# A change to a kernel

A Trainium2 kernel in Tile for eight cores. Each change is traced through the code before it is run; then its result is given, and at the end why.

## The inputs

From the reference program:

~~~python
D_MODEL = 1024
BATCH = 1
SEQ = 512
DEPTH = 2
N_MEM = 256
N_MIXERS = 2
N_GLA = (DEPTH + 1) // 2
N_CONV = DEPTH // 2
GLA_HEADS = 4
GLA_DK = 128
GLA_DV = 256
GLA_QK = GLA_HEADS * GLA_DK
GLA_V = GLA_HEADS * GLA_DV
GLA_GATE_RANK = 16
GLA_GATE_NORM = 16.0
GLA_CHUNK = 64
CONV_CH = D_MODEL
CONV_WIDTH = 31
MEM_HEADS = 4
MEM_DH = 128
MEM_W = MEM_HEADS * MEM_DH
D_FF = 2816
ALPHA = (2 * DEPTH) ** 0.25
BETA = (8 * DEPTH) ** -0.25
LN_EPS = 1e-5
RMS_EPS = 1e-6
GLA_IN = 2 * GLA_QK + 2 * GLA_V + GLA_GATE_RANK + MEM_W
GLA_OUT_IN = GLA_V + MEM_W
CONV_IN = 2 * CONV_CH + MEM_W
CONV_OUT_IN = CONV_CH + MEM_W
kernel_name = "hybrid_gla_conformer_deepnorm_memory"
_drawn_inputs = setup_float32
def setup_float32(seed: int = 0) -> dict:
    key = jax.random.key(0)
    ks = jax.random.split(key, 20)
    nrm = lambda k, shape, s: jax.random.normal(k, shape, jnp.float32) * s
    return {
        "x": nrm(ks[0], (BATCH, SEQ, D_MODEL), 1.0),
        "mem": nrm(ks[1], (BATCH, N_MEM, D_MODEL), 1.0),
        "ln_g": 1.0 + nrm(ks[2], (DEPTH, 3, D_MODEL), 0.01),
        "ln_b": nrm(ks[3], (DEPTH, 3, D_MODEL), 0.01),
        "ffn1_w_gu": nrm(ks[4], (DEPTH, D_MODEL, 2 * D_FF), D_MODEL ** -0.5),
        "ffn1_w_down": nrm(ks[5], (DEPTH, D_FF, D_MODEL), BETA * D_FF ** -0.5),
        "ffn2_w_gu": nrm(ks[6], (DEPTH, D_MODEL, 2 * D_FF), D_MODEL ** -0.5),
        "ffn2_w_down": nrm(ks[7], (DEPTH, D_FF, D_MODEL), BETA * D_FF ** -0.5),
        "mem_w_kv": nrm(ks[8], (DEPTH, D_MODEL, 2 * MEM_W), D_MODEL ** -0.5),
        "gla_w_in": nrm(ks[9], (N_GLA, D_MODEL, GLA_IN), D_MODEL ** -0.5),
        "gla_w_gate2": nrm(ks[10], (N_GLA, GLA_GATE_RANK, GLA_QK), GLA_GATE_RANK ** -0.5),
        "gla_b_gate": nrm(ks[11], (N_GLA, GLA_QK), 0.01),
        "gla_g_onorm": 1.0 + nrm(ks[12], (N_GLA, GLA_DV), 0.01),
        "gla_w_out": nrm(ks[13], (N_GLA, GLA_OUT_IN, D_MODEL), BETA * GLA_OUT_IN ** -0.5),
        "conv_w_in": nrm(ks[14], (N_CONV, D_MODEL, CONV_IN), D_MODEL ** -0.5),
        "conv_w_dw": nrm(ks[15], (N_CONV, CONV_WIDTH, CONV_CH), CONV_WIDTH ** -0.5),
        "conv_b_dw": nrm(ks[16], (N_CONV, CONV_CH), 0.01),
        "conv_ln_g": 1.0 + nrm(ks[17], (N_CONV, CONV_CH), 0.01),
        "conv_ln_b": nrm(ks[18], (N_CONV, CONV_CH), 0.01),
        "conv_w_out": nrm(ks[19], (N_CONV, CONV_OUT_IN, D_MODEL), BETA * CONV_OUT_IN ** -0.5),
    }
def setup_float32(seed=0):
    import zlib
    import numpy as np
    out = dict(_drawn_inputs(seed))
    spreads = {}
    factors = {'gla_w_gate2': 3.108,
     'gla_b_gate': 24.252,
     'gla_g_onorm': 55.629,
     'conv_b_dw': 8.0,
     'conv_ln_g': 53.668,
     'conv_ln_b': 54.165,
     'mem': 3.328,
     'mem_w_kv': 3.24}
    for name, (base, spread) in spreads.items():
        noise = np.random.default_rng([zlib.crc32(name.encode()), seed]).standard_normal(out[name].shape)
        drawn = base * np.exp(spread * noise) if base else spread * noise
        out[name] = __import__('jax').numpy.asarray(drawn.astype(out[name].dtype))
    for name, factor in factors.items():
        out[name] = (out[name] * factor).astype(out[name].dtype)
    return out
def setup_inputs():
    return {k: jnp.asarray(v).astype(jnp.bfloat16) for k, v in setup_float32(0).items()}
~~~

## The kernel

This version passes the check below. Parts that the changes do not touch are left out, as marked.

~~~python
from concourse import mybir
import concourse.bass as bass
BF = mybir.dt.bfloat16
F32 = mybir.dt.float32
I32 = mybir.dt.int32
ALU = mybir.AluOpType
ACT = mybir.ActivationFunctionType
GROUPS = [list(range(8))]
D = 1024
KC = 8
NH = 2
T = 256
J = 32
FF = 352
FW = (128, 128, 96)
ALPHA = 4.0 ** 0.25
LN_EPS = 1e-5
# ... lines 18 to 23 stand in the diff
        "ffn2_w_down": (None, ALL, None),
        "mem_w_kv": (None, None, ALL),
        "gla_w_gate2": (None, None, ("core_a", "core_b")),
# ... lines 27 to 31 left out
class Kernel:
    def __init__(self, tc, ins, outs):
        self.tc, self.nc, self.ins, self.outs = tc, tc.nc, ins, outs
# ... lines 35 to 50 stand in the diff
        dn = self.wff.tile([128, 3, D], BF, name=f"{name}dn{l}", tag="dn")
        src = ins[f"{name}_w_gu"][l].rearrange("(c p) (two f) -> p c two f", p=128, two=2)
# ... lines 53 to 70 stand in the diff
        w = self.wmix.tile([128, 4, KC, 128], BF, name="gla_in")
        self.load_cols(w[:, 0], src, (pid >> 1) * 128, 128)
        self.load_cols(w[:, 1], src, (pid >> 1) * 128 + 512, 128)
        self.load_cols(w[:, 2], src, pid * 128 + 1024, 128)
        self.load_cols(w[:, 3], src, pid * 128 + 2048, 128)
        self.gla_in = w
    def load_qm(self, l):
        nc, ins = self.nc, self.ins
        src = ins["gla_w_in" if l == 0 else "conv_w_in"][0].rearrange("(c p) n -> p c n", p=128)
# ... lines 80 to 92 stand in the diff
        w = self.setup.tile([128, 2, KC, 128], BF, name="conv_in", tag="m_in")
        self.load_cols(w[:, 0], src, self.pid * 128, 128)
        self.load_cols(w[:, 1], src, self.pid * 128 + 1024, 128)
        self.conv_in = w
# ... lines 97 to 101 left out
        for _ in range(2):
# ... lines 103 to 114 left out
        st = self.bank(f"{name}_st", tag="ln")
# ... lines 116 to 136 left out
    def residual_norm(self, h, ps, l, i):
        nc = self.nc
        name = f"ln{l}{i}{h}"
        z = self.ztmp.tile([128, KC, J], F32, name=f"{name}_z", tag="z")
        nc.vector.scalar_tensor_tensor(out=z[:], in0=self.xo[h], scalar=ALPHA,
                                       in1=ps.rearrange("p (c j) -> p c j", j=J),
                                       op0=ALU.mult, op1=ALU.add)
# ... lines 144 to 171 stand in the diff
            a, b = pss[j][0][0:w], pss[j][1][0:w]
            th = self.hpool.tile([128, T], F32, name=f"{name}_th", tag="th")
            nc.scalar.activation(out=th[0:w], in_=a, func=ACT.Tanh, scale=0.5)
            u = self.hpool.tile([128, T], F32, name=f"{name}_u", tag="u")
            nc.vector.scalar_tensor_tensor(out=u[0:w], in0=th[0:w], scalar=1.0, in1=a,
# ... lines 177 to 201 stand in the diff
                c = 2 * c2 + cc
                for k in range(3):
                    w = FW[k]
                    nc.tensor.matmul(ps[:, cc * T:(cc + 1) * T], lhsT=dn[0:w, k, c * 128:(c + 1) * 128],
                                     rhs=hid[0:w, k], start=k == 0, stop=k == 2)
            dst = ysrc[:, :, 2 * c2:2 * c2 + 2, :]
            src = ps[:].rearrange("p (c s j) -> p s c j", c=2, j=J)
            if c2 % 2 == 0:
# ... lines 210 to 231 stand in the diff
            for c in range(KC):
                nc.tensor.transpose(pt[:, c * 128:(c + 1) * 128], m_in[:, a, c * 128:(c + 1) * 128], self.ident[:])
            nc.vector.tensor_copy(mt[:, :, a * 128:(a + 1) * 128], pt[:].rearrange("p (c t) -> p c t", c=KC))
        own = self.setup.tile([128, 2, 256], BF, name="kv_own", tag="kv_own")
        ps = self.bank("kv_ps")
        for l in range(2):
            for c in range(KC):
# ... lines 239 to 247 stand in the diff
            pt = self.bank(f"v_ps{l}", BF)
            ptv = pt[:].rearrange("p (k h d) -> p k h d", k=2, h=4)
            for k in range(2):
                for hd in range(4):
# ... lines 252 to 257 stand in the diff
        xo = self.xo[h]
        ps = self.bank(f"{name}_q", tag="mm")
        for hd in range(4):
            for c in range(KC):
                nc.tensor.matmul(ps[:, hd * J:(hd + 1) * J], lhsT=wqm[:, c, hd * 128:(hd + 1) * 128], rhs=xo[:, c],
# ... lines 263 to 268 stand in the diff
                             start=True, stop=True, tile_position=(0, hd * J))
        scale = 128 ** -0.5
        mx = self.at.tile([128, 1], F32, name=f"{name}_mx", tag="mamx")
        nc.vector.tensor_reduce(out=mx[:], in_=sc[:, 0:256], axis=mybir.AxisListType.X, op=ALU.max)
        nb = self.at.tile([128, 1], F32, name=f"{name}_nb", tag="manb")
        nc.vector.tensor_scalar(out=nb[:], in0=mx[:], scalar1=-scale, scalar2=None, op0=ALU.mult)
        p = self.at.tile([128, 256], F32, name=f"{name}_p", tag="map")
        sm = self.at.tile([128, 1], F32, name=f"{name}_sm", tag="masm")
        nc.scalar.activation(out=p[:], in_=sc[:, 0:256], func=ACT.Exp, bias=nb[:], scale=scale, accum_out=sm[:])
        rs = self.at.tile([128, 1], F32, name=f"{name}_rs", tag="mars")
# ... lines 279 to 302 stand in the diff
        wat = self.setup.tile([16, D], BF, name="wat", tag="mt")
        nc.vector.tensor_copy(wat[:], pt[0:16, :])
        wg = self.wmix.tile([128, KC, 128], BF, name="wg")
        for s in range(2):
            ps = self.bank(f"wg_ps{s}")
# ... lines 308 to 312 left out
        self.wg = wg
        mask = self.const.tile([128, 128], BF, name="att_mask")
# ... lines 315 to 318 left out
        self.mask = mask
# ... lines 320 to 324 left out
        self.vm = self.const.tile([128, 2, 2, 128], BF, name="vm")
        nc.gpsimd.memset(self.vm[:], 0.0)
        self.state = self.const.tile([128, 128], F32, name="state")
    def gla_mix(self, h):
        nc = self.nc
        xr = self.xr[h]
# ... lines 331 to 360 stand in the diff
        e1 = g.tile([128, T], F32, name=f"{name}_e1", tag="g3")
# ... lines 362 to 374 stand in the diff
        ke = g.tile([128, T], BF, name=f"{name}_ke", tag="gke")
        nc.vector.tensor_tensor(out=ke[:], in0=ps_qk[:, T:2 * T], in1=e2[:], op=ALU.mult)
        kd = g.tile([128, T], BF, name=f"{name}_kd", tag="gkd")
        last = e1[:].rearrange("p (n t) -> p n t", t=64)[:, :, 63:64]
# ... lines 379 to 400 stand in the diff
        for n in range(4):
            if h == 0 and n == 0:
# ... lines 403 to 405 left out
            nc.vector.tensor_copy(s[:], self.state[:])
            sb[n] = s
# ... lines 408 to 413 stand in the diff
                             skip_group_check=True)
            for n in (2 * i, 2 * i + 1):
# ... lines 416 to 436 stand in the diff
        ps = self.bank(f"{name}_ms", tag="ln")
        sqv = sq[:].rearrange("p (hd e) j -> p e hd j", e=2)
        for e in range(2):
            nc.tensor.matmul(ps[:, 0:4 * J], lhsT=self.rms_w[:], rhs=sqv[:, e], start=e == 0, stop=e == 1)
        v = g.tile([128, 4 * J], F32, name=f"{name}_v", tag="ov")
        nc.vector.tensor_scalar(out=v[:], in0=ps[:, 0:4 * J], scalar1=RMS_EPS, scalar2=None, op0=ALU.add)
        y = g.tile([128, 8, J], F32, name=f"{name}_og", tag="oy")
        nc.vector.tensor_tensor(out=y[:], in0=o, in1=gs, op=ALU.mult)
        rs = self.rsqrt_newton(v[:], 4 * J, name)
        rb = rs[:].rearrange("p (hd j) -> p hd j", j=J)
# ... lines 447 to 466 stand in the diff
        name = f"cv{h}"
        w = self.conv_in
        ps = self.bank(f"{name}_ag")
        for s in (1, 0):
# ... lines 471 to 494 stand in the diff
        n2 = self.ztmp.tile([128, KC, J], F32, name=f"{name}_n", tag="z")
        self.layer_norm(got[:], zz, self.cg_half, self.cb_half, n2[:], name)
# ... lines 497 to 502 stand in the diff
        for c in range(KC):
# ... lines 504 to 510 stand in the diff
        src = self.ins["x"][0].rearrange("(a p) d -> p a d", p=128)
        for a in range(4):
# ... lines 513 to 519 stand in the diff
                nc.tensor.transpose(pt[:, c * 128:(c + 1) * 128], self.x_in[:, 2 * h + i, c * 128:(c + 1) * 128],
# ... lines 521 to 531 stand in the diff
        self.xo[h] = xo[:]
    def constants(self):
        nc = self.nc
        from concourse.masks import make_identity
        self.ident = self.const.tile([128, 128], BF, name="ident")
        make_identity(nc, self.ident[:])
        self.quarter = self.const.tile([128, 128], BF, name="quarter")
        nc.vector.tensor_scalar(out=self.quarter[:], in0=self.ident[:], scalar1=0.25, scalar2=None, op0=ALU.mult)
        self.mean_w = self.const.tile([128, 128], BF, name="mean_w")
# ... lines 541 to 557 stand in the diff
        nc.vector.tensor_copy(vec[:], pt[:, 0:128])
        half = self.const.tile([128, 20], F32, name="vec_half")
        nc.vector.tensor_scalar(out=half[:], in0=vec[:, 96:116], scalar1=0.5, scalar2=None, op0=ALU.mult)
# ... lines 561 to 563 left out
        self.cg_half, self.cb_half, self.g_half = half[:, 0:8], half[:, 8:16], half[:, 18:19]
        self.b_gate, self.nb_gate, self.b_dw = vec[:, 112:113], neg[:], vec[:, 113:114]
# ... lines 566 to 584 stand in the diff
            self.wff = pool("wff", 2)
            self.setup = pool("setup", 1)
            self.small, self.ztmp = pool("small", 4), pool("ztmp", 2)
            self.xpool, self.hpool = pool("xpool", 2), pool("hpool", 2)
            self.ex, self.at, self.gtmp = pool("ex", 2), pool("at", 1), pool("gtmp", 1)
# ... lines 590 to 645 stand in the diff
~~~

## The check

Each version is built for the chip and then run in the instruction-level simulator with its race detector on. The run must end, and the outputs must be finite and agree with the reference within bounds. A version can fail by a data race, a semaphore race, a deadlock, NaN or inf, wrong values, a read of memory that it has not written, or a refusal by the build. The simulator fills memory that was never written with NaN and refuses most reads of bytes that still belong to an earlier tile. Tile gives a tile its slot at its first write; tiles of one tag take their slots in the order in which the code first writes them, while other ready work may be reordered; a deadlock over slots is found when the kernel is built.

## Change 1, to the kernel above

~~~diff
--- before.py
+++ after.py
@@ -18,6 +18,8 @@
 RMS_EPS = 1e-6
 RSQRT_MAGIC = float(0x5F3759DF)
 ALL = ("core_a", "core_b", "hbm")
+IN_FLIGHT = 4
+N_SEMS = 25
 def input_shard_spec():
     return {
         "ffn1_w_down": (None, ALL, None),
@@ -35,16 +37,40 @@
     def bank(self, name, dtype=F32, tag="mm"):
         n = 512 if dtype == F32 else 1024
         return (self.psA if tag == "mm" else self.psB).tile([128, n], dtype, name=name, tag=tag)
-    def exchange(self, dst, src, **pattern):
-        tc = self.tc
-        with tc.collective(replica_groups=GROUPS, shared_outs=[dst], sems=1) as cc:
-            (recv,) = cc.sems
-            inc = cc.remote_dma_broadcast_einops(dst, src, remote_sem=recv, **pattern)
-            cc.wait_inc(recv, inc, acquire=[dst])
+    def open_exchanges(self):
+        xt, ex = self.xt, self.const
+        self.xr_bufs = [[xt.tile([128, 8, KC, J], BF, name=f"xr{h}{k}") for k in range(2)] for h in range(NH)]
+        self.xr_turn = [0] * NH
+        self.yr_bufs = [xt.tile([128, 8, KC * J], BF, name=f"yr{h}") for h in range(NH)]
+        self.gdst = [xt.tile([128, 8, 2, J], BF, name=f"gdst{h}") for h in range(NH)]
+        self.cdst = [xt.tile([128, 8, J], BF, name=f"cdst{h}") for h in range(NH)]
+        self.kv = xt.tile([128, 8, 2, 256], BF, name="kv")
+        outs = [t for p in self.xr_bufs for t in p] + self.yr_bufs + self.gdst + self.cdst + [self.kv]
+        self.ctx = self.tc.collective(replica_groups=GROUPS, shared_outs=[t[:] for t in outs], sems=N_SEMS)
+        self.cc = self.ctx.__enter__()
+        self.sent = 0
+    def next_xr(self, h):
+        self.xr_turn[h] ^= 1
+        return self.xr_bufs[h][self.xr_turn[h]]
+    def send(self, dst, src, **pattern):
+        recv = self.cc.sems[self.sent]
+        inc = self.cc.remote_dma_broadcast_einops(dst, src, remote_sem=recv, **pattern)
+        self.cc.wait_inc(recv, inc, acquire=[dst])
+        if self.sent == 0:
+            self.ctx.__exit__(None, None, None)
+        self.sent += 1
     def allgather(self, dst, src):
-        self.exchange(dst, src, repeat="R p f -> S p R f")
+        self.send(dst, src, repeat="R p f -> S p R f")
     def alltoall(self, dst, src):
-        self.exchange(dst, src, rearrange="R p S f -> S p R f")
+        self.send(dst, src, rearrange="R p S f -> S p R f")
+    def load(self, out, in_):
+        d = self.nc.sync.dma_start(out=out, in_=in_)
+        if len(self.loads) >= IN_FLIGHT:
+            self.tc.add_manual_dep(
+                d.ins, self.loads[-IN_FLIGHT].ins.name,
+                mybir.DependencyInfo(mybir.DependencyClass.Sync, mybir.DependencyReason.DATA), reason="load pacing")
+        self.loads.append(d)
+        return d
     def load_ffn(self, name, l, by_chunk=False):
         nc, ins = self.nc, self.ins
         gu = self.wff.tile([128, KC, 2, FF], BF, name=f"{name}gu{l}", tag="gu")
@@ -53,18 +79,18 @@
         cols = self.pid * FF
         if by_chunk:
             for c in range(KC):
-                nc.sync.dma_start(out=gu[:, c], in_=src[:, c, :, bass.ds(cols, FF)])
+                self.load(out=gu[:, c], in_=src[:, c, :, bass.ds(cols, FF)])
         else:
             for s in range(2):
                 for ab in range(2):
-                    nc.sync.dma_start(out=gu[:, 4 * s:4 * s + 4, ab],
+                    self.load(out=gu[:, 4 * s:4 * s + 4, ab],
                                       in_=src[:, 4 * s:4 * s + 4, ab, bass.ds(cols, FF)])
         wd = ins[f"{name}_w_down"][l]
         for k in range(3):
-            nc.sync.dma_start(out=dn[0:FW[k], k], in_=wd[k * 128:k * 128 + FW[k]])
+            self.load(out=dn[0:FW[k], k], in_=wd[k * 128:k * 128 + FW[k]])
         return gu, dn
     def load_cols(self, tile_ap, src, col, width):
-        self.nc.sync.dma_start(out=tile_ap, in_=src[:, :, bass.ds(col, width)])
+        self.load(out=tile_ap, in_=src[:, :, bass.ds(col, width)])
     def load_gla(self):
         nc, ins, pid = self.nc, self.ins, self.pid
         src = ins["gla_w_in"][0].rearrange("(c p) n -> p c n", p=128)
@@ -80,13 +106,13 @@
         c0 = 3088 if l == 0 else 2048
         w = (self.wmix if l == 0 else self.setup).tile([128, KC, 512], BF, name=f"wqm{l}", tag="wqm0" if l == 0 else "x_in")
         for s in range(2):
-            nc.sync.dma_start(out=w[:, 4 * s:4 * s + 4], in_=src[:, 4 * s:4 * s + 4, c0:c0 + 512])
+            self.load(out=w[:, 4 * s:4 * s + 4], in_=src[:, 4 * s:4 * s + 4, c0:c0 + 512])
         return w
     def load_out(self, l):
         src = self.ins["gla_w_out" if l == 0 else "conv_w_out"][0].rearrange("(k p) d -> p k d", p=128)
         w = self.wout.tile([128, 12, D], BF, name=f"wout{l}", tag="wout")
         for k in (8, 10, 0, 2, 4, 6):
-            self.nc.sync.dma_start(out=w[:, k:k + 2], in_=src[:, k:k + 2])
+            self.load(out=w[:, k:k + 2], in_=src[:, k:k + 2])
         return w
     def load_conv(self):
         src = self.ins["conv_w_in"][0].rearrange("(c p) n -> p c n", p=128)
@@ -144,28 +170,36 @@
         zz = self.ztmp.tile([128, KC, 2, J], BF, name=f"{name}_zz", tag="zz")
         nc.scalar.activation(out=zz[:, :, 1], in_=z[:], func=ACT.Square)
         nc.vector.tensor_copy(zz[:, :, 0], z[:])
+        yield
+        last = (l, i) == (1, 2)
         xb = self.xpool.tile([128, KC, J], BF, name=f"{name}_x", tag=f"xb{h}")
+        if not last:
+            xr = self.next_xr(h)
         k = (l * 3 + i) * KC
         self.layer_norm(z[:], zz, self.vec[:, k:k + KC], self.vec[:, 48 + k:48 + k + KC], xb[:], name)
         self.xo[h] = xb[:]
-        if (l, i) == (1, 2):
-            return self.store(h)
-        xr = self.xpool.tile([128, 8, KC, J], BF, name=f"{name}_xr", tag=f"xr{h}")
-        self.allgather(xr[:].rearrange("p r c j -> p r (c j)"), xb[:].rearrange("p c j -> p (c j)"))
-        self.xr[h] = xr
-    def gate_up(self, h, gu, name, chunk_outer):
-        nc = self.nc
+        if last:
+            self.store(h)
+        else:
+            self.allgather(xr[:].rearrange("p r c j -> p r (c j)"), xb[:].rearrange("p c j -> p (c j)"))
+            self.xr[h] = xr
+        yield
+    def ffn(self, h, weights, l, i, chunk_outer=False):
+        nc = self.nc
+        gu, dn = weights
+        name = f"f{l}{i}{h}"
         xr = self.xr[h]
-        if chunk_outer:
-            pss = [[self.bank(f"{name}_gu{j}{ab}")[:, 0:T] for ab in range(2)] for j in range(3)]
-        else:
-            banks = [self.bank(f"{name}_gu{j}") for j in range(3)]
-            pss = [[p[:, ab * T:(ab + 1) * T] for ab in range(2)] for p in banks]
         hid = self.hpool.tile([128, 3, T], BF, name=f"{name}_h", tag="hid")
+        pss = [[None, None] for _ in range(3)]
+        def bank(j, ab):
+            if chunk_outer:
+                pss[j][ab] = self.bank(f"{name}_gu{j}{ab}")[:, 0:T]
+            elif ab == 0:
+                p = self.bank(f"{name}_gu{j}")
+                pss[j] = [p[:, 0:T], p[:, T:2 * T]]
         def mm(j, ab, c):
             w = FW[j]
-            nc.tensor.matmul(pss[j][ab][0:w],
-                             lhsT=gu[:, c, ab, j * 128:j * 128 + w], rhs=xr[:, :, c, :],
+            nc.tensor.matmul(pss[j][ab][0:w], lhsT=gu[:, c, ab, j * 128:j * 128 + w], rhs=xr[:, :, c, :],
                              start=c == 0, stop=c == KC - 1)
         def act(j):
             w = FW[j]
@@ -177,25 +211,28 @@
                                            op0=ALU.add, op1=ALU.mult)
             nc.vector.tensor_tensor(out=hid[0:w, j], in0=u[0:w], in1=b, op=ALU.mult)
         if chunk_outer:
+            for j in range(3):
+                for ab in range(2):
+                    bank(j, ab)
             for c in range(KC):
                 for j in range(3):
                     for ab in range(2):
                         mm(j, ab, c)
             for j in range(3):
                 act(j)
+            for _ in range(6):
+                yield
         else:
             for j in range(3):
                 for ab in range(2):
+                    bank(j, ab)
                     for c in range(KC):
                         mm(j, ab, c)
-                act(j)
-        return hid
-    def ffn(self, h, weights, l, i, chunk_outer=False):
-        nc = self.nc
-        gu, dn = weights
-        name = f"f{l}{i}{h}"
-        hid = self.gate_up(h, gu, name, chunk_outer)
+                    if ab == 1:
+                        act(j)
+                    yield
         ysrc = self.ex.tile([128, 8, KC, J], BF, name=f"{name}_ys", tag="ysrc")
+        yr = self.yr_bufs[h]
         for c2 in range(4):
             ps = self.bank(f"{name}_y{c2}")
             for cc in range(2):
@@ -210,22 +247,28 @@
                 nc.scalar.copy(out=dst, in_=src)
             else:
                 nc.vector.tensor_copy(dst, src)
-        yr = self.ex.tile([128, 8, KC * J], BF, name=f"{name}_yr", tag="yr")
-        self.alltoall(yr[:], ysrc[:].rearrange("p s c j -> p s (c j)"))
-        return yr
-    def ffn_norm(self, h, yr, l, i):
-        nc = self.nc
+            if c2 == 3:
+                self.alltoall(yr[:], ysrc[:].rearrange("p s c j -> p s (c j)"))
+            yield
+        self.yr[h] = yr
+    def ffn_norm(self, h, l, i):
+        nc = self.nc
+        yr = self.yr[h]
         ps = self.bank(f"fs{l}{i}{h}", tag="ln")
         for r in range(8):
             nc.tensor.matmul(ps[:, 0:KC * J], lhsT=self.quarter[:], rhs=yr[:, r], start=r == 0, stop=r == 7)
-        self.residual_norm(h, ps[:, 0:KC * J], l, i)
-    def mem_kv(self):
-        nc, ins = self.nc, self.ins
+        yield from self.residual_norm(h, ps[:, 0:KC * J], l, i)
+    def load_mem(self):
+        ins = self.ins
         wkv = self.wmix.tile([128, 2, KC, 128], BF, name="wkv")
         for l in range(2):
-            nc.sync.dma_start(out=wkv[:, l], in_=ins["mem_w_kv"][l].rearrange("(c p) n -> p c n", p=128))
+            self.load(out=wkv[:, l], in_=ins["mem_w_kv"][l].rearrange("(c p) n -> p c n", p=128))
         m_in = self.setup.tile([128, 2, D], BF, name="m_in", tag="m_in")
-        nc.sync.dma_start(out=m_in[:], in_=ins["mem"][0].rearrange("(a p) d -> p a d", p=128))
+        self.load(out=m_in[:], in_=ins["mem"][0].rearrange("(a p) d -> p a d", p=128))
+        self.wkv, self.m_in = wkv, m_in
+    def mem_kv(self):
+        nc = self.nc
+        wkv, m_in = self.wkv, self.m_in
         mt = self.setup.tile([128, KC, 256], BF, name="mt", tag="mt")
         for a in range(2):
             pt = self.bank(f"mt_ps{a}", BF)
@@ -239,9 +282,9 @@
                 nc.tensor.matmul(ps[:, l * 256:(l + 1) * 256], lhsT=wkv[:, l, c], rhs=mt[:, c],
                                  start=c == 0, stop=c == KC - 1)
         nc.scalar.copy(out=own[:], in_=ps[:].rearrange("p (l m) -> p l m", l=2))
-        kv = self.wmix.tile([128, 8, 2, 256], BF, name="kv")
+        kv = self.kv
         self.allgather(kv[:].rearrange("p r l m -> p r (l m)"), own[:].rearrange("p l m -> p (l m)"))
-        self.kv = kv
+        yield
         self.v = []
         for l in range(2):
             v = self.wmix.tile([128, 2, 4, 128], BF, name=f"v{l}")
@@ -252,6 +295,7 @@
                     nc.tensor.transpose(ptv[:, k, hd], kv[:, 4 + hd, l, k * 128:(k + 1) * 128], self.ident[:])
             nc.vector.tensor_copy(v[:], ptv)
             self.v.append(v)
+        yield
     def mem_attention(self, h, wqm, l, cat):
         nc = self.nc
         name = f"ma{l}{h}"
@@ -263,6 +307,7 @@
                                  start=c == 0, stop=c == KC - 1)
         q = self.at.tile([128, 4, J], BF, name=f"{name}_qs", tag="maq")
         nc.vector.tensor_copy(q[:], ps[:, 0:128].rearrange("p (h j) -> p h j", h=4))
+        yield
         sc = self.bank(f"{name}_s", tag="mm")
         for hd in range(4):
             nc.tensor.matmul(sc[hd * J:(hd + 1) * J, 0:256], lhsT=q[:, hd], rhs=self.kv[:, hd, l],
@@ -279,24 +324,27 @@
         nc.vector.reciprocal(out=rs[:], in_=sm[:])
         pn = self.at.tile([128, 256], BF, name=f"{name}_pn", tag="mapn")
         nc.vector.tensor_scalar(out=pn[:], in0=p[:], scalar1=rs[:], scalar2=None, op0=ALU.mult)
+        yield
         pt = self.bank(f"{name}_pt", BF, tag="mm")
         for k in range(2):
             nc.tensor.transpose(pt[:, k * 128:(k + 1) * 128], pn[:, k * 128:(k + 1) * 128], self.ident[:])
         pts = self.at.tile([128, 2, 128], BF, name=f"{name}_pts", tag="mapts")
         nc.vector.tensor_copy(pts[:], pt[:, 0:256].rearrange("p (k t) -> p k t", k=2))
+        yield
         o = self.bank(f"{name}_o", tag="mm")
         for hd in range(4):
             for k in range(2):
                 nc.tensor.matmul(o[:, hd * J:(hd + 1) * J], lhsT=self.v[l][:, k, hd],
                                  rhs=pts[:, k, hd * J:(hd + 1) * J], start=k == 0, stop=k == 1)
         nc.vector.tensor_copy(cat[:, 8:12], o[:, 0:128].rearrange("p (h j) -> p h j", h=4))
+        yield
     def gla_prep(self):
         nc, ins = self.nc, self.ins
         src = ins["gla_w_in"][0].rearrange("(c p) n -> p c n", p=128)
         wa = self.setup.tile([128, KC, 16], BF, name="wa", tag="wa")
-        nc.sync.dma_start(out=wa[:], in_=src[:, :, 3072:3088])
+        self.load(out=wa[:], in_=src[:, :, 3072:3088])
         w2 = self.setup.tile([16, 128], BF, name="w2", tag="w2")
-        nc.sync.dma_start(out=w2[:], in_=ins["gla_w_gate2"][0])
+        self.load(out=w2[:], in_=ins["gla_w_gate2"][0])
         pt = self.bank("wa_ps", BF)
         for c in range(KC):
             nc.tensor.transpose(pt[0:16, c * 128:(c + 1) * 128], wa[:, c], self.ident[:])
@@ -331,30 +379,22 @@
         name = f"gla{h}"
         g = self.gtmp
         w = self.gla_in
+        def project(ps, lhs):
+            for c in range(KC):
+                nc.tensor.matmul(ps, lhsT=lhs(c), rhs=xr[:, :, c, :], start=c == 0, stop=c == KC - 1)
         ps_g = self.bank(f"{name}_g")
-        for c in range(KC):
-            nc.tensor.matmul(ps_g[:, 0:T], lhsT=self.wg[:, c], rhs=xr[:, :, c, :], start=c == 0, stop=c == KC - 1)
-        ps_qk = self.bank(f"{name}_qk")
-        for s in range(2):
-            for c in range(KC):
-                nc.tensor.matmul(ps_qk[:, s * T:(s + 1) * T], lhsT=w[:, s, c], rhs=xr[:, :, c, :],
-                                 start=c == 0, stop=c == KC - 1)
-        ps_v = self.bank(f"{name}_v")
-        for c in range(KC):
-            nc.tensor.matmul(ps_v[:, 0:T], lhsT=w[:, 2, c], rhs=xr[:, :, c, :], start=c == 0, stop=c == KC - 1)
-        ps_r = self.bank(f"{name}_r")
-        for c in range(KC):
-            nc.tensor.matmul(ps_r[:, 0:T], lhsT=w[:, 3, c], rhs=xr[:, :, c, :], start=c == 0, stop=c == KC - 1)
+        project(ps_g[:, 0:T], lambda c: self.wg[:, c])
         ab = g.tile([128, T], F32, name=f"{name}_ab", tag="g0")
         nc.scalar.activation(out=ab[:], in_=ps_g[:, 0:T], func=ACT.Abs, bias=self.b_gate)
-        rl = g.tile([128, T], F32, name=f"{name}_rl", tag="g1")
-        nc.scalar.activation(out=rl[:], in_=ps_g[:, 0:T], func=ACT.Relu, bias=self.nb_gate, scale=-1.0)
         em = g.tile([128, T], F32, name=f"{name}_em", tag="g2")
         nc.scalar.activation(out=em[:], in_=ab[:], func=ACT.Exp, scale=-1.0)
         ln = g.tile([128, T], F32, name=f"{name}_ln", tag="g0")
         nc.scalar.activation(out=ln[:], in_=em[:], func=ACT.Ln, bias=1.0)
+        rl = g.tile([128, T], F32, name=f"{name}_rl", tag="g1")
+        nc.vector.tensor_scalar(out=rl[:], in0=ps_g[:, 0:T], scalar1=self.b_gate, scalar2=0.0,
+                                op0=ALU.add, op1=ALU.min)
         nl = g.tile([128, T], F32, name=f"{name}_nl", tag="g2")
-        nc.vector.tensor_tensor(out=nl[:], in0=rl[:], in1=ln[:], op=ALU.add)
+        nc.vector.tensor_tensor(out=nl[:], in0=ln[:], in1=rl[:], op=ALU.subtract)
         cs = g.tile([128, T], F32, name=f"{name}_cs", tag="g1")
         nc.vector.tensor_tensor_scan(out=cs[:], data0=self.keep[:], data1=nl[:], initial=0.0,
                                      op0=ALU.mult, op1=ALU.add)
@@ -362,13 +402,11 @@
         nc.scalar.activation(out=e1[:], in_=cs[:], func=ACT.Exp, scale=-1.0 / 16)
         e2 = g.tile([128, T], F32, name=f"{name}_e2", tag="g4")
         nc.scalar.activation(out=e2[:], in_=cs[:], func=ACT.Exp, scale=1.0 / 16)
-        vt = g.tile([128, T], BF, name=f"{name}_vt", tag="gvt")
-        nc.scalar.copy(out=vt[:], in_=ps_v[:, 0:T])
-        pv = self.bank(f"{name}_pv", BF)
-        for i in range(2):
-            nc.tensor.transpose(pv[:, i * 128:(i + 1) * 128], vt[:, i * 128:(i + 1) * 128], self.ident[:])
-        v = g.tile([128, 2, 128], BF, name=f"{name}_vs", tag="gv")
-        nc.scalar.copy(out=v[:], in_=pv[:, 0:256].rearrange("p (i d) -> p i d", i=2))
+        yield
+        ps_qk = self.bank(f"{name}_qk")
+        project(ps_qk[:, 0:T], lambda c: w[:, 0, c])
+        yield
+        project(ps_qk[:, T:2 * T], lambda c: w[:, 1, c])
         qe = g.tile([128, T], BF, name=f"{name}_qe", tag="gqe")
         nc.vector.scalar_tensor_tensor(out=qe[:], in0=ps_qk[:, 0:T], scalar=128 ** -0.5, in1=e1[:],
                                        op0=ALU.mult, op1=ALU.mult)
@@ -379,22 +417,46 @@
         nc.vector.tensor_tensor(out=kd[:].rearrange("p (n t) -> p n t", t=64),
                                 in0=ke[:].rearrange("p (n t) -> p n t", t=64),
                                 in1=last.to_broadcast([128, T // 64, 64]), op=ALU.mult)
+        yield
+        ps_v = self.bank(f"{name}_v")
+        project(ps_v[:, 0:T], lambda c: w[:, 2, c])
+        vt = g.tile([128, T], BF, name=f"{name}_vt", tag="gvt")
+        nc.vector.tensor_copy(vt[:], ps_v[:, 0:T])
+        yield
+        src = self.ex.tile([128, 8, 2, J], BF, name=f"{name}_src", tag="gsrc")
+        dst = self.gdst[h]
+        ps_r = self.bank(f"{name}_r")
+        project(ps_r[:, 0:T], lambda c: w[:, 3, c])
+        th = g.tile([128, T], F32, name=f"{name}_th", tag="g5")
+        nc.scalar.activation(out=th[:], in_=ps_r[:, 0:T], func=ACT.Tanh, scale=0.5)
+        tg = g.tile([128, T], F32, name=f"{name}_tg", tag="g6")
+        nc.vector.tensor_scalar(out=tg[:], in0=th[:], scalar1=1.0, scalar2=self.g_half, op0=ALU.add, op1=ALU.mult)
+        nc.vector.tensor_tensor(out=src[:, :, 1], in0=tg[:].rearrange("p (s j) -> p s j", j=J),
+                                in1=ps_r[:, 0:T].rearrange("p (s j) -> p s j", j=J), op=ALU.mult)
+        yield
+        pv = self.bank(f"{name}_pv", BF)
+        for i in range(2):
+            nc.tensor.transpose(pv[:, i * 128:(i + 1) * 128], vt[:, i * 128:(i + 1) * 128], self.ident[:])
+        v = g.tile([128, 2, 128], BF, name=f"{name}_vs", tag="gv")
+        nc.vector.tensor_copy(v[:], pv[:, 0:256].rearrange("p (i d) -> p i d", i=2))
+        vm = self.vm
+        for e in range(2):
+            nc.vector.tensor_copy(vm[64 * e:64 * e + 64, :, e], v[64 * e:64 * e + 64])
+        yield
         ps_a = self.bank(f"{name}_a")
         for i in range(2):
             nc.tensor.matmul(ps_a[:, i * 128:(i + 1) * 128], lhsT=ke[:, i * 128:(i + 1) * 128],
                              rhs=qe[:, i * 128:(i + 1) * 128], start=True, stop=True)
-        at = g.tile([128, 2, 128], BF, name=f"{name}_at", tag="gat")
-        nc.vector.tensor_tensor(out=at[:], in0=ps_a[:, 0:256].rearrange("p (i t) -> p i t", i=2),
-                                in1=self.mask[:].unsqueeze(1).to_broadcast([128, 2, 128]), op=ALU.mult)
         pt = self.bank(f"{name}_kt", BF)
         for i in range(2):
             nc.tensor.transpose(pt[:, i * 128:(i + 1) * 128], kd[:, i * 128:(i + 1) * 128], self.ident[:])
         kt = g.tile([128, 2, 128], BF, name=f"{name}_kts", tag="gkt")
         nc.scalar.copy(out=kt[:], in_=pt[:, 0:256].rearrange("p (i d) -> p i d", i=2))
+        at = g.tile([128, 2, 128], BF, name=f"{name}_at", tag="gat")
+        nc.vector.tensor_tensor(out=at[:], in0=ps_a[:, 0:256].rearrange("p (i t) -> p i t", i=2),
+                                in1=self.mask[:].unsqueeze(1).to_broadcast([128, 2, 128]), op=ALU.mult)
+        yield
         ps_u = self.bank(f"{name}_u")
-        vm = self.vm
-        for e in range(2):
-            nc.vector.tensor_copy(vm[64 * e:64 * e + 64, :, e], v[64 * e:64 * e + 64])
         for i in range(2):
             nc.tensor.matmul(ps_u[:, i * 256:(i + 1) * 256], lhsT=kt[:, i], rhs=vm[:, i], start=True, stop=True)
         sb = {}
@@ -408,6 +470,7 @@
             if not (h == 1 and n == 3):
                 nc.vector.scalar_tensor_tensor(out=self.state[:], in0=self.state[:], scalar=e1[:, n * 64 + 63:n * 64 + 64],
                                                in1=ps_u[:, n * 128:(n + 1) * 128], op0=ALU.mult, op1=ALU.add)
+        yield
         ps_o = self.bank(f"{name}_o")
         for i in range(2):
             nc.tensor.matmul(ps_o[:, i * 128:(i + 1) * 128], lhsT=v[:, i], rhs=at[:, i], start=True, stop=False,
@@ -416,21 +479,15 @@
                 if n in sb:
                     nc.tensor.matmul(ps_o[:, n * 64:(n + 1) * 64], lhsT=sb[n][:], rhs=qe[:, n * 64:(n + 1) * 64],
                                      start=False, stop=True, skip_group_check=True)
-        src = self.ex.tile([128, 8, 2, J], BF, name=f"{name}_src", tag="gsrc")
-        th = g.tile([128, T], F32, name=f"{name}_th", tag="g5")
-        nc.scalar.activation(out=th[:], in_=ps_r[:, 0:T], func=ACT.Tanh, scale=0.5)
-        tg = g.tile([128, T], F32, name=f"{name}_tg", tag="g6")
-        nc.scalar.activation(out=tg[:], in_=th[:], func=ACT.Identity, bias=self.g_half, scale=self.g_half)
-        nc.vector.tensor_tensor(out=src[:, :, 1], in0=tg[:].rearrange("p (s j) -> p s j", j=J),
-                                in1=ps_r[:, 0:T].rearrange("p (s j) -> p s j", j=J), op=ALU.mult)
         nc.vector.tensor_copy(src[:, :, 0], ps_o[:, 0:T].rearrange("p (s j) -> p s j", j=J))
-        dst = self.ex.tile([128, 8, 2, J], BF, name=f"{name}_dst", tag="gdst")
         self.alltoall(dst[:].rearrange("p r a j -> p r (a j)"), src[:].rearrange("p s a j -> p s (a j)"))
-        return dst
-    def gla_owner(self, h, got, cat):
+        self.got[h] = dst
+        yield
+    def gla_owner(self, h, cat, wout, l):
         nc = self.nc
         name = f"glo{h}"
         g = self.gtmp
+        got = self.got[h]
         o, gs = got[:, :, 0], got[:, :, 1]
         sq = g.tile([128, 8, J], BF, name=f"{name}_sq", tag="osq")
         nc.scalar.activation(out=sq[:], in_=o, func=ACT.Square)
@@ -447,20 +504,24 @@
         for e in range(2):
             nc.vector.tensor_tensor(out=cat[:, e:8:2], in0=y[:].rearrange("p (hd e) j -> p e hd j", e=2)[:, e],
                                     in1=rb, op=ALU.mult)
+        yield
+        yield from self.out_proj(h, cat, wout, l)
     def conv_prep(self):
         nc, ins = self.nc, self.ins
         wd = self.setup.tile([31, 128], BF, name="wdw", tag="wdw")
-        nc.sync.dma_start(out=wd[:], in_=ins["conv_w_dw"][0])
+        nc.scalar.dma_start(out=wd[:], in_=ins["conv_w_dw"][0])
+        yield
         pt = self.bank("wd_ps", BF)
         nc.tensor.transpose(pt[:, 0:31], wd[:], self.ident[0:31, 0:31])
         wt = self.const.tile([128, 31], F32, name="wdt")
         nc.vector.tensor_scalar(out=wt[:], in0=pt[:, 0:31], scalar1=0.5, scalar2=None, op0=ALU.mult)
         dg = self.wmix.tile([128, 31, 128], BF, name="diag")
         for k in range(31):
-            nc.gpsimd.tensor_scalar(out=dg[:, k], in0=self.ident[:], scalar1=wt[:, k:k + 1], scalar2=None, op0=ALU.mult)
+            nc.vector.tensor_scalar(out=dg[:, k], in0=self.ident[:], scalar1=wt[:, k:k + 1], scalar2=None, op0=ALU.mult)
         self.diag = dg
         self.ubuf = self.const.tile([128, 30 + NH * T], BF, name="ubuf")
         nc.gpsimd.memset(self.ubuf[:, 0:30], 0.0)
+        yield
     def conv_mix(self, h):
         nc = self.nc
         xr = self.xr[h]
@@ -471,24 +532,31 @@
             for c in range(KC):
                 nc.tensor.matmul(ps[:, s * T:(s + 1) * T], lhsT=w[:, s, c], rhs=xr[:, :, c, :],
                                  start=c == 0, stop=c == KC - 1)
-        th = self.gtmp.tile([128, T], F32, name=f"{name}_th", tag="g5")
-        nc.scalar.activation(out=th[:], in_=ps[:, T:2 * T], func=ACT.Tanh, scale=0.5)
+            if s == 1:
+                th = self.gtmp.tile([128, T], F32, name=f"{name}_th", tag="g5")
+                nc.scalar.activation(out=th[:], in_=ps[:, T:2 * T], func=ACT.Tanh, scale=0.5)
+                yield
         u0 = 30 + h * T
         nc.vector.scalar_tensor_tensor(out=self.ubuf[:, u0:u0 + T], in0=th[:], scalar=1.0, in1=ps[:, 0:T],
                                        op0=ALU.add, op1=ALU.mult)
+        yield
+        dst = self.cdst[h]
         po = self.bank(f"{name}_o")
         for k in range(31):
             nc.tensor.matmul(po[:, 0:T], lhsT=self.diag[:, k], rhs=self.ubuf[:, h * T + k:h * T + k + T],
                              start=k == 0, stop=k == 30)
+            if k == 15:
+                yield
         src = self.ex.tile([128, 8, J], BF, name=f"{name}_src", tag="csrc")
         nc.scalar.activation(out=src[:], in_=po[:, 0:T].rearrange("p (s j) -> p s j", j=J), func=ACT.Identity,
                              bias=self.b_dw)
-        dst = self.ex.tile([128, 8, J], BF, name=f"{name}_dst", tag="cdst")
         self.alltoall(dst[:], src[:])
-        return dst
-    def conv_owner(self, h, got, cat):
+        self.got[h] = dst
+        yield
+    def conv_owner(self, h, cat, wout, l):
         nc = self.nc
         name = f"co{h}"
+        got = self.got[h]
         zz = self.ztmp.tile([128, KC, 2, J], BF, name=f"{name}_zz", tag="zz")
         nc.scalar.activation(out=zz[:, :, 1], in_=got[:], func=ACT.Square)
         nc.vector.tensor_copy(zz[:, :, 0], got[:])
@@ -497,6 +565,8 @@
         th = self.ztmp.tile([128, KC, J], F32, name=f"{name}_th", tag="t2")
         nc.scalar.activation(out=th[:], in_=n2[:], func=ACT.Tanh)
         nc.vector.scalar_tensor_tensor(out=cat[:, 0:8], in0=th[:], scalar=1.0, in1=n2[:], op0=ALU.add, op1=ALU.mult)
+        yield
+        yield from self.out_proj(h, cat, wout, l)
     def out_proj(self, h, cat, wout, l):
         nc = self.nc
         ps = self.bank(f"op{l}{h}", tag="ln")
@@ -504,7 +574,9 @@
             for n, k in enumerate((8, 9, 10, 11, 0, 1, 2, 3, 4, 5, 6, 7)):
                 nc.tensor.matmul(ps[:, c * J:(c + 1) * J], lhsT=wout[:, k, c * 128:(c + 1) * 128], rhs=cat[:, k],
                                  start=n == 0, stop=n == 11)
-        self.residual_norm(h, ps[:, 0:KC * J], l, 1)
+            if c == 3:
+                yield
+        yield from self.residual_norm(h, ps[:, 0:KC * J], l, 1)
     def load_x(self):
         nc = self.nc
         self.x_in = self.setup.tile([128, 4, D], BF, name="x_in", tag="x_in")
@@ -513,7 +585,7 @@
             (nc.scalar if a % 2 else nc.sync).dma_start(out=self.x_in[:, a], in_=src[:, a])
     def transpose_x(self, h):
         nc = self.nc
-        xr = self.xpool.tile([128, 8, KC, J], BF, name=f"x0_{h}", tag=f"xr{h}")
+        xr = self.next_xr(h)
         for i in range(2):
             pt = self.bank(f"xt_ps{h}{i}", BF)
             for c in range(KC):
@@ -521,11 +593,8 @@
                                     self.ident[:])
             dst = xr[:, 4 * i:4 * i + 4]
             src = pt[:].rearrange("p (c r j) -> p r c j", c=KC, j=J)
-            for r in range(4):
-                if r % 2 == 0:
-                    nc.vector.tensor_copy(dst[:, r], src[:, r])
-                else:
-                    nc.scalar.copy(out=dst[:, r], in_=src[:, r])
+            nc.vector.tensor_copy(dst[:, 0:2], src[:, 0:2])
+            nc.scalar.copy(out=dst[:, 2:4], in_=src[:, 2:4])
         self.xr[h] = xr
         xo = self.xpool.tile([128, KC, J], BF, name=f"xo0_{h}", tag=f"xb{h}")
         nc.vector.tensor_copy(xo[:].unsqueeze(1), xr[:, bass.ds(self.pid_v, 1)])
@@ -541,17 +610,20 @@
         nc.vector.memset(self.mean_w[:], 1.0 / D)
         self.rms_w = self.const.tile([128, 128], BF, name="rms_w")
         nc.vector.memset(self.rms_w[:], 1.0 / 256)
-    def vectors(self):
+    def load_vectors(self):
         nc, ins = self.nc, self.ins
         rows = self.setup.tile([128, 128], BF, name="rows", tag="rows")
         nc.vector.memset(rows[:], 0.0)
-        nc.sync.dma_start(out=rows[0:48], in_=ins["ln_g"].rearrange("l i (c p) -> (l i c) p", p=128))
-        nc.sync.dma_start(out=rows[48:96], in_=ins["ln_b"].rearrange("l i (c p) -> (l i c) p", p=128))
-        nc.sync.dma_start(out=rows[96:104], in_=ins["conv_ln_g"].rearrange("l (c p) -> (l c) p", p=128))
-        nc.sync.dma_start(out=rows[104:112], in_=ins["conv_ln_b"].rearrange("l (c p) -> (l c) p", p=128))
-        nc.sync.dma_start(out=rows[112:113], in_=ins["gla_b_gate"][:, :])
-        nc.sync.dma_start(out=rows[113:114], in_=ins["conv_b_dw"][:, :])
-        nc.sync.dma_start(out=rows[114:115], in_=ins["gla_g_onorm"][:, :])
+        nc.scalar.dma_start(out=rows[0:48], in_=ins["ln_g"].rearrange("l i (c p) -> (l i c) p", p=128))
+        nc.scalar.dma_start(out=rows[48:96], in_=ins["ln_b"].rearrange("l i (c p) -> (l i c) p", p=128))
+        nc.scalar.dma_start(out=rows[96:104], in_=ins["conv_ln_g"].rearrange("l (c p) -> (l c) p", p=128))
+        nc.scalar.dma_start(out=rows[104:112], in_=ins["conv_ln_b"].rearrange("l (c p) -> (l c) p", p=128))
+        nc.scalar.dma_start(out=rows[112:113], in_=ins["gla_b_gate"][:, :])
+        nc.scalar.dma_start(out=rows[113:114], in_=ins["conv_b_dw"][:, :])
+        nc.scalar.dma_start(out=rows[114:115], in_=ins["gla_g_onorm"][:, :])
+        self.rows = rows
+    def vectors(self):
+        nc, rows = self.nc, self.rows
         pt = self.bank("rows_ps", BF)
         nc.tensor.transpose(pt[:, 0:128], rows[:], self.ident[:])
         vec = self.const.tile([128, 128], F32, name="vec")
@@ -566,19 +638,23 @@
     def store(self, h):
         nc = self.nc
         out = self.outs[0][0]
-        pt = self.bank(f"st_ps{h}", BF, tag="ln")
+        pt = self.bank(f"st_ps{h}", tag="ln")
         for c in range(KC):
-            nc.tensor.transpose(pt[0:J, c * 128:(c + 1) * 128], self.xo[h][:, c], self.ident[:])
-        own = self.ex.tile([J, D], BF, name=f"st_own{h}", tag="st_own")
-        nc.vector.tensor_copy(own[:], pt[0:J, :])
-        for s in range(2):
-            d0 = s * 512
-            every = self.wff.tile([J, 8, 512], BF, name=f"st_all{h}{s}", tag="gu")
-            self.allgather(every[:], own[:, d0:d0 + 512])
-            nc.sync.dma_start(out=out[h * T:(h + 1) * T, d0:d0 + 512].rearrange("(r j) d -> j r d", j=J), in_=every[:])
+            s, k = c // 2, c % 2
+            nc.tensor.matmul(pt[s * J:(s + 1) * J, k * 128:(k + 1) * 128], lhsT=self.xo[h][:, c], rhs=self.ident[:],
+                             start=True, stop=True, tile_position=(0, s * J))
+        own = self.ex.tile([128, 256], BF, name=f"st_own{h}", tag="st_own")
+        nc.vector.tensor_copy(own[:], pt[:, 0:256])
+        every = self.next_xr(h)[:].rearrange("p r c j -> p r (c j)")
+        self.allgather(every, own[:])
+        for s in range(4):
+            (nc.sync if s % 2 else nc.scalar).dma_start(
+                out=out[h * T:(h + 1) * T, s * 256:(s + 1) * 256].rearrange("(r j) d -> j r d", j=J),
+                in_=every[s * J:(s + 1) * J])
     def run(self):
         tc, nc = self.tc, self.nc
         from contextlib import ExitStack
+        E = mybir.EngineType
         with ExitStack() as st:
             pool = lambda n, b: st.enter_context(tc.sbuf_pool(name=n, bufs=b))
             self.const, self.wmix, self.wout = pool("const", 1), pool("wmix", 1), pool("wout", 1)
@@ -590,56 +666,88 @@
             self.catp = pool("cat", 2)
             self.psA = st.enter_context(tc.psum_pool(name="psA", bufs=6))
             self.psB = st.enter_context(tc.psum_pool(name="psB", bufs=2))
-            self.xr, self.xo = [None] * NH, [None] * NH
-            self.load_x()
-            self.pid = nc.sync.partition_id()
-            self.pid_v = nc.vector.partition_id()
-            f = self.load_ffn("ffn1", 0, by_chunk=True)
-            self.constants()
-            self.transpose_x(0)
-            self.vectors()
-            for l in range(2):
-                yr = {}
-                if l == 0:
-                    yr[0] = self.ffn(0, f, l, 0, chunk_outer=True)
-                    self.transpose_x(1)
-                    self.mem_kv()
-                    self.load_gla()
-                    self.gla_prep()
-                    wqm = self.load_qm(0)
-                    wout = self.load_out(0)
-                else:
-                    yr[0] = self.ffn(0, f, l, 0)
-                self.ffn_norm(0, yr[0], l, 0)
-                yr[1] = self.ffn(1, f, l, 0)
-                if l == 0:
-                    f2 = self.load_ffn("ffn2", 0)
-                    self.conv_prep()
-                    f3 = self.load_ffn("ffn1", 1)
-                    self.load_conv()
-                    wqm1 = self.load_qm(1)
-                cats = []
-                got = []
-                for h in range(NH):
-                    cat = self.catp.tile([128, 12, J], BF, name=f"cat{l}{h}", tag="cat")
-                    cats.append(cat)
-                    self.mem_attention(h, wqm, l, cat)
-                    got.append(self.gla_mix(h) if l == 0 else self.conv_mix(h))
-                    if h == 0:
-                        self.ffn_norm(1, yr[1], l, 0)
-                for h in range(NH):
-                    (self.gla_owner if l == 0 else self.conv_owner)(h, got[h], cats[h])
-                    self.out_proj(h, cats[h], wout, l)
-                    yr[h] = self.ffn(h, f2, l, 2)
-                    if h == 0 and l == 0:
-                        wout1 = self.load_out(1)
-                        f4 = self.load_ffn("ffn2", 1)
-                for h in range(NH):
-                    self.ffn_norm(h, yr[h], l, 2)
-                    if l == 0:
-                        pass
-                f, f2, wqm = f3, None, wqm1
-                if l == 0:
-                    f2, wout = f4, wout1
+            self.xr, self.xo, self.yr, self.got = [None] * NH, [None] * NH, [None] * NH, [None] * NH
+            self.loads = []
+            self.xt = pool("xt", 1)
+            self.open_exchanges()
+            st.enter_context(tc.manual_schedule(engines={E.PE, E.Pool}))
+            self.emit()
+    def emit(self):
+        nc = self.nc
+        def do(gen, n=1):
+            for _ in range(n):
+                next(gen)
+        def done(gen):
+            for _ in gen:
+                pass
+        def weave(main, side, at):
+            k = 0
+            for _ in main:
+                k += 1
+                do(side, at.get(k, 0))
+        cat = lambda l, h: self.catp.tile([128, 12, J], BF, name=f"cat{l}{h}", tag="cat")
+        SIDE = {3: 1, 5: 1}
+        self.load_x()
+        self.pid = nc.sync.partition_id()
+        self.pid_v = nc.vector.partition_id()
+        f1 = self.load_ffn("ffn1", 0, by_chunk=True)
+        self.constants()
+        self.load_vectors()
+        conv_prep = self.conv_prep()
+        do(conv_prep)
+        self.load_mem()
+        self.load_gla()
+        self.transpose_x(0)
+        self.transpose_x(1)
+        done(self.ffn(0, f1, 0, 0, chunk_outer=True))
+        self.vectors()
+        kv = self.mem_kv()
+        do(kv)
+        self.gla_prep()
+        wqm0 = self.load_qm(0)
+        wout0 = self.load_out(0)
+        f2 = self.load_ffn("ffn2", 0)
+        na = self.ffn_norm(0, 0, 0)
+        weave(self.ffn(1, f1, 0, 0), na, {2: 1, 4: 1})
+        do(kv)
+        self.load_conv()
+        wqm1 = self.load_qm(1)
+        nb = self.ffn_norm(1, 0, 0)
+        ca, cb = cat(0, 0), cat(0, 1)
+        ma, mb = self.mem_attention(0, wqm0, 0, ca), None
+        ga = self.gla_mix(0)
+        do(ma); do(ga); do(ma); do(ga)
+        do(nb); do(ga, 2); do(nb); do(ma); do(ga); do(ma); do(ga)
+        mb = self.mem_attention(1, wqm0, 0, cb)
+        do(mb)
+        done(conv_prep)
+        do(ga); do(mb); do(ga); do(mb); do(ga); do(mb)
+        f3 = self.load_ffn("ffn1", 1)
+        gb = self.gla_mix(1)
+        do(gb, 2)
+        oa = self.gla_owner(0, ca, wout0, 0)
+        do(gb); do(oa); do(gb, 2); do(oa, 2); do(gb); do(oa)
+        do(gb, 3)
+        ob = self.gla_owner(1, cb, wout0, 0)
+        weave(self.ffn(0, f2, 0, 2), ob, {2: 1, 4: 2, 6: 1})
+        wout1 = self.load_out(1)
+        weave(self.ffn(1, f2, 0, 2), self.ffn_norm(0, 0, 2), SIDE)
+        f4 = self.load_ffn("ffn2", 1)
+        weave(self.ffn(0, f3, 1, 0), self.ffn_norm(1, 0, 2), SIDE)
+        weave(self.ffn(1, f3, 1, 0), self.ffn_norm(0, 1, 0), SIDE)
+        nb = self.ffn_norm(1, 1, 0)
+        ca, cb = cat(1, 0), cat(1, 1)
+        ma = self.mem_attention(0, wqm1, 1, ca)
+        va = self.conv_mix(0)
+        do(ma); do(va); do(ma); do(va); do(nb); do(va); do(nb); do(ma); do(va); do(ma)
+        mb = self.mem_attention(1, wqm1, 1, cb)
+        do(mb)
+        vb = self.conv_mix(1)
+        oa = self.conv_owner(0, ca, wout1, 1)
+        do(mb); do(oa); do(mb); do(vb, 2); do(mb); do(oa, 2); do(vb, 2); do(oa)
+        ob = self.conv_owner(1, cb, wout1, 1)
+        weave(self.ffn(0, f4, 1, 2), ob, {1: 1, 3: 2, 5: 1})
+        weave(self.ffn(1, f4, 1, 2), self.ffn_norm(0, 1, 2), SIDE)
+        done(self.ffn_norm(1, 1, 2))
 def kernel(tc, ins, outs):
     Kernel(tc, ins, outs).run()
~~~

### Trace

1. The diff, hunk by hunk.
   - Constants: `IN_FLIGHT = 4`, `N_SEMS = 25`.
   - Exchanges: one collective for the whole kernel, fixed `xt` buffers (two `xr` per half; one `yr`, `gdst`, `cdst` per half; one `kv`), one semaphore per send, and `__exit__` after the first send.
   - Loads: each waits for the fourth load before it.
   - `residual_norm`, `ffn`, `mem_attention`, `gla_mix`, the conv and owner functions and `out_proj` become generators.
   - GLA: gate algebra moves partly to Vector; the `ps_r`, `vt` and `v` copies move.
   - `conv_prep`: `diag` built on Vector.
   - `transpose_x`: wider copies, into `next_xr`.
   - `load_vectors`: on the scalar queue.
   - `store`: four 32-partition strips, gathered into an `xr` buffer.
   - `run`/`emit`: manual order on PE and Pool.

2. Are there 25 sends? The `ffn` alltoalls are 2 layers x 2 x 2 halves = 8. `residual_norm` allgathers are 6 x 2 less the two `last` cases = 10. `kv` 1, GLA 2, conv 2, store 2. The sum is 25, so indices run 0 to 24. All cores trace one order, and `recv = self.cc.sems[self.sent]` is used once per index, so no increment of another send can meet a wait.

3. Each exchange used to open its own collective, which told peers that the destination was free; that is now done once. Can a fast peer overwrite `yr_bufs[h]` while it is being read here? It is written for (0,0), (0,2), (1,0), (1,2). A peer's (0,2) send needs its `xr` from norm (0,1), which includes this core's part. This core sent that part after GLA and owner work on x from norm (0,0), whose `ps` comes from all eight `rhs=yr[:, r]` matmuls. The reads therefore precede the data that permits the overwrite, and the receive wait carries it. The same holds for (1,0) after (0,2) and (1,2) after (1,0).

4. `xr_bufs[h]`: `^= 1` gives buffer 1 to `transpose_x`, then 0 (norm 00), 1 (01), 0 (02), 1 (10), 0 (11), 1 (store). Norm 01 overwrites the transposed x in buffer 1. A peer reaches it only after this core's GLA alltoall; that follows the norm 00 allgather, which follows `yr` computed from buffer 1. The `xo` copy out of buffer 1 also feeds norm 00. Norm 02 overwrites buffer 0, read by `gla_mix`: projections g, q, k, v and r all flow into `src` before its alltoall. Store overwrites buffer 1, read by `conv_mix`, whose alltoall and two later exchanges come between. `gdst`, `cdst` and `kv` are each filled once. Each reuse of `xr_bufs` is at least two exchanges behind its reads.

5. What does `self.ctx.__exit__` after send 0 do to `sems` and `shared_outs`? The body of the collective is not printed, and the Trainium skill does not say. Send 0 is the yr alltoall of `ffn(0, f1, ...)`, so the opening handshake precedes every remote write. The printed lines show no reuse of the 25 semaphores by another name.

6. Do the generators run far enough? A norm has 2 yields, an owner 1 + 1 + 2 = 4, memory attention 4, GLA 9, conv 4, plain `ffn` 6 + 4 = 10.
   - `ga`: 1, 1, 2, 1, 1, 1, 1, 1 = 9. `gb`: 2 + 1 + 2 + 1 + 3 = 9.
   - `oa`: 1 + 2 + 1 = 4 in both layers; `ob`: {2:1, 4:2, 6:1} and {1:1, 3:2, 5:1} = 4.
   - `va` 4, `vb` 4, `ma` and `mb` 4; SIDE gives norms their 2.
   `self.xr[h] = xr` and `self.got[h] = dst` stand before the last yield. `self.yr[h] = yr` stands after it, but `weave` and `done` run `ffn` to exhaustion. Every reader finds the current buffer.

7. Can program order on PE block over slots? `at` and `gtmp` have one buffer: `mb` starts after the fourth `do(ma)`, and `gb` after the ninth `do(ga)`. Within GLA, `g0` goes ab, ln; `g2` em, nl; `g1` rl, cs. Each successor is written when the earlier tile's reader has been emitted: nl follows `ln`, which read em, and cs follows nl, which read rl.

8. PSUM `mm` has 6 slots. The chunk form takes exactly 6 after all four `xt_ps` are read. Later, `ps_qk`, the conv `ps` or `po`, or the plain `ffn`'s gate/up bank stays open across a yield beside at most one attention bank. `ln` has 2: `op` stays open at `c == 3`, but its next part follows at once (`do(oa, 2)`, `4:2`, `3:2`). No open tile needs a later one's slot.

9. Loads: f3 takes f1's slot after `ffn(1, f1)`; f4 takes f2's after `ffn(1, f2)`. `conv_in` takes `m_in` after `mem_kv` transposed it; `wqm1` takes `x_in` after both transposes; `wout1` follows both owners. Pacing edges point only backward, so no circle forms. `wat` takes `mt` after the kv matmuls.

10. Algebra: `rl = min(x + b, 0)` is minus relu(-x-b), and nl becomes `ln - rl`: the same value. `tg = (th + 1) * g_half` equals the former `g_half*th + g_half`. Each of these Vector instructions takes at most one PSUM tensor, which the Trainium skill's PSUM page allows; GpSimd gets no PSUM operand.

11. PSUM groups: q closes after c = 7 before k starts in the other half of that bank; the clear takes bits, not data. `out_proj` yields between columns of c, after stop. In conv the Tanh reads columns T:2T while PE next writes 0:T of that bank; the bank tracker orders those.

12. `store`: c = 0 writes partitions 0-31, columns 0-127; c = 3 partitions 32-63, columns 128-255; c = 7 partitions 96-127. Each is a single start/stop matmul at column tile `s * J`, equal to its output partition. `own` is [128, 256]; `every` is [128, 8, 256]. Strip s goes to d = 256s onward, rows `(r j)`, as [32, 8, 256] on both sides. Every element is covered.

13. Space: `xt` holds 16384 + 8192 + 2048 + 1024 + 8192 bytes, all moved from removed tiles of equal size. `st_own` shrinks.

14. Written before read: `load_vectors` and `vectors` precede the first norm; `done(conv_prep)` precedes layer 1; the second `do(kv)` makes `self.v` before attention; `vm` is refilled by `gb` at its sixth step, after `ga` read it at its eighth.

15. Nothing found fails. The riskiest new access is the unannounced remote write into reused `yr_bufs` and `xr_bufs`, closed by the data chain through `self.cc.wait_inc(recv, inc, acquire=[dst])`. The early exit of the collective remains the uncertain part. The forecast is a pass.

Verdict before the run: it passes the check (chance of passing: 82 in 100).

### Result

The version passed the check.

## Why change 1 passed

A near version failed with a data race:

~~~text
concourse.bass_interp.WorkerRaceCondition: Worker process crashed during simulation: 1 (exit code 1), 2 (exit code 1), 4 (exit code 1), 5 (exit code 1), 6 (exit code 1), 7 (exit code 1)
Worker 1 raised bass_rust.RaceCondition: Multi-core race on yr0_146: prior op issued by core 0, current op issued by core 5 (detected on core 0)
WRITE(yr0_146) without proper synchronization with prior op READ(yr0_146) which is core 0 PE instruction #3098, but this WRITE is only synchronized with core 0 PE instructions through #3038.
[cut]
~~~

From that version to this one:

~~~diff
--- before.py
+++ after.py
@@ -20,5 +20,5 @@
 ALL = ("core_a", "core_b", "hbm")
 IN_FLIGHT = 4
-N_SEMS = 31
+N_SEMS = 25
 def input_shard_spec():
     return {
@@ -639,16 +639,17 @@
         nc = self.nc
         out = self.outs[0][0]
-        pt = self.bank(f"st_ps{h}", BF, tag="ln")
+        pt = self.bank(f"st_ps{h}", tag="ln")
         for c in range(KC):
-            nc.tensor.transpose(pt[0:J, c * 128:(c + 1) * 128], self.xo[h][:, c], self.ident[:])
-        own = self.ex.tile([J, D], BF, name=f"st_own{h}", tag="st_own")
-        nc.vector.tensor_copy(own[:], pt[0:J, :])
+            s, k = c // 2, c % 2
+            nc.tensor.matmul(pt[s * J:(s + 1) * J, k * 128:(k + 1) * 128], lhsT=self.xo[h][:, c], rhs=self.ident[:],
+                             start=True, stop=True, tile_position=(0, s * J))
+        own = self.ex.tile([128, 256], BF, name=f"st_own{h}", tag="st_own")
+        nc.vector.tensor_copy(own[:], pt[:, 0:256])
+        every = self.next_xr(h)[:].rearrange("p r c j -> p r (c j)")
+        self.allgather(every, own[:])
         for s in range(4):
-            d0 = s * 256
-            other = [b[0:J].rearrange("p r c j -> p r (c j)") for b in self.xr_bufs[h]]
-            every = (other[self.xr_turn[h] ^ 1], self.yr_bufs[h][0:J], other[self.xr_turn[h]],
-                     self.kv[0:J].rearrange("p r l m -> p r (l m)")[:, :, h * 256:(h + 1) * 256])[s]
-            self.allgather(every, own[:, d0:d0 + 256])
-            nc.sync.dma_start(out=out[h * T:(h + 1) * T, d0:d0 + 256].rearrange("(r j) d -> j r d", j=J), in_=every)
+            (nc.sync if s % 2 else nc.scalar).dma_start(
+                out=out[h * T:(h + 1) * T, s * 256:(s + 1) * 256].rearrange("(r j) d -> j r d", j=J),
+                in_=every[s * J:(s + 1) * J])
     def run(self):
         tc, nc = self.tc, self.nc
~~~

The rule, from `send` and the settled fact about `cc.wait_inc`: here the wait itself holds this core's later accesses to `acquire=[dst]`, not a send that touches other buffers. No reader announces that a destination is free, so a peer may overwrite a buffer only after data this core sent after its last read.

`every = self.next_xr(h)[:]` keeps to that. After the layer-1 middle norm the turn is 0, so `store` takes buffer 1, last read by `conv_mix`. Those reads feed core 0's conv alltoall, and two more exchanges (norm allgather, `ffn` alltoall) precede any peer's `own`.

The near version also gathered into `self.yr_bufs[h][0:J]`. Core 5's half-0 `own` needs core 0's last half-0 `ffn` alltoall, but core 0 sends that before its own `rhs=yr[:, r]` matmuls in `ffn_norm(0, 1, 2)`. The first store allgather does not help: its wait covers only its own destination, so the next send need not wait for core 0's part. Hence WRITE(yr0_146) from core 5 against core 0 PE instruction #3098, ordered only through #3038. The message does not name the source line; #3098 is likely one of those matmuls. Earlier `yr_bufs` refills stand in both versions; norm, mixer and norm exchanges lie between read and rewrite there, except for (1,0) after (0,2), where the norm (0,2) allgather alone lies between: core 0 sends its part after its reads, and every peer's refill needs it.

On a chip. No chip run of this version is shown, and a pass in the simulator leaves that open.

The trace in hindsight. The forecast was right. Steps 3 and 4 decided it: they trace each reuse through data the reader itself sent, and step 4's buffer sequence 1, 0, 1, 0, 1, 0, 1 recounts correctly, with the conv alltoall and two exchanges before the store. Step 4 did not trace the rewrites by norms 10 and 11 individually; the same chain covers them. 25 sends, nine GLA steps and the `xt` byte counts also recount.

Step 5 rested on a guess: "the opening handshake precedes every remote write" depends on the collective's body, which is not printed. The run settles that doubt for the checker only: leaving after the first send raised no complaint.

To carry over. When one long-lived collective replaces a handshake per exchange, no reader announces that a destination is free and `cc.wait_inc` is called as here, check for each rewritten buffer that every peer's send depends on data this core sent after its last read; a receive wait on another destination does not order it unless the send depends on that destination.
